# A change to a kernel

A Trainium2 kernel in raw Bass. Each change is traced through the code before it is run; then its result is given, and at the end why.

## The inputs

From the reference program:

~~~python
D_MODEL = 2048
BATCH = 1
SEQ = 256
DEPTH = 1
DEC_BATCH = 8
DEC_SEQ = 4
PAST_LEN = 2048
PAGE_SIZE = 128
HG_HEADS = 16
HG_KDIM = 128
HG_VDIM = D_MODEL // HG_HEADS
HG_CHUNK = 64
ML_HEADS = 8
ML_VDIM = D_MODEL // ML_HEADS
ML_QKDIM = ML_VDIM // 2
ML_CHUNK = 64
D_FF = ((8 * D_MODEL // 3 + 255) // 256) * 256
CONV_W = 3
EPS = 1e-6
HG_KW = HG_HEADS * HG_KDIM
HG_VW = HG_HEADS * HG_VDIM
ML_QKW = ML_HEADS * ML_QKDIM
ML_VW = ML_HEADS * ML_VDIM
IN_SPLITS = (HG_KW, HG_KW, HG_VW, HG_VW, ML_QKW, ML_QKW, ML_VW, ML_HEADS, ML_HEADS, ML_VW, D_MODEL, D_MODEL)
D_IN = sum(IN_SPLITS)
kernel_name = 'hgrn2_mlstm_convffn_adaln_step'
_drawn_inputs = setup_inputs
def setup_inputs(seed: int = 0) -> dict:
    key = jax.random.key(seed)
    ks = jax.random.split(key, 24)
    nrm = lambda k, shape, s: jax.random.normal(k, shape, jnp.float32) * s
    D = D_MODEL
    return {
        'x_prompt': nrm(ks[0], (BATCH, SEQ, D), 1.0),
        'x_sample': nrm(ks[1], (DEC_BATCH, DEC_SEQ, D), 1.0),
        'c_prompt': nrm(ks[2], (BATCH, D), 1.0),
        'c_sample': nrm(ks[3], (DEC_BATCH, D), 1.0),
        'state_hgrn': nrm(ks[4], (DEPTH, DEC_BATCH, HG_HEADS, HG_KDIM, HG_VDIM), 0.5),
        'state_mlstm_C': nrm(ks[5], (DEPTH, DEC_BATCH, ML_HEADS, ML_QKDIM, ML_VDIM), 0.5),
        'state_mlstm_n': nrm(ks[6], (DEPTH, DEC_BATCH, ML_HEADS, ML_QKDIM), 0.5),
        'state_mlstm_m': nrm(ks[7], (DEPTH, DEC_BATCH, ML_HEADS), 1.0),
        'state_conv': nrm(ks[8], (DEPTH, DEC_BATCH, CONV_W - 1, D_FF), 1.0),
        'ada_w': nrm(ks[9], (DEPTH, D, 6 * D), 0.5 * D ** -0.5),
        'ada_b': nrm(ks[10], (DEPTH, 6 * D), 0.02),
        'w_in': nrm(ks[11], (DEPTH, D, D_IN), D ** -0.5),
        'hg_lb_logits': nrm(ks[12], (DEPTH + 1, HG_KW), 0.1),
        'hg_norm_w': 1.0 + nrm(ks[13], (DEPTH, HG_VW), 0.02),
        'ml_i_bias': nrm(ks[14], (DEPTH, ML_HEADS), 0.1),
        'ml_f_bias': jnp.linspace(3.0, 6.0, ML_HEADS, dtype=jnp.float32)[None, :] + nrm(ks[15], (DEPTH, ML_HEADS), 0.1),
        'ml_norm_w': 1.0 + nrm(ks[16], (DEPTH, ML_VW), 0.02),
        'w_out': nrm(ks[17], (DEPTH, D, D), D ** -0.5),
        'conv_w': nrm(ks[18], (DEPTH, CONV_W, D_FF), CONV_W ** -0.5),
        'conv_b': nrm(ks[19], (DEPTH, D_FF), 0.02),
        'w_up': nrm(ks[20], (DEPTH, D, 2 * D_FF), D ** -0.5),
        'w_down': nrm(ks[21], (DEPTH, D_FF, D), D_FF ** -0.5),
        'final_norm_w': 1.0 + nrm(ks[22], (D,), 0.02),
    }
def setup_inputs(seed=0):
    import zlib
    import numpy as np
    out = dict(_drawn_inputs(seed))
    spreads = {}
    factors = {'hg_norm_w': 8.0, 'ml_norm_w': 8.0, 'conv_b': 8.0, 'final_norm_w': 2.829}
    for name, (base, spread) in spreads.items():
        noise = np.random.default_rng([zlib.crc32(name.encode()), seed]).standard_normal(out[name].shape)
        drawn = base * np.exp(spread * noise) if base else spread * noise
        out[name] = __import__('jax').numpy.asarray(drawn.astype(out[name].dtype))
    for name, factor in factors.items():
        out[name] = (out[name] * factor).astype(out[name].dtype)
    return out
~~~

## The kernel

This version passes the check below. Parts that the changes do not touch are left out, as marked.

~~~python
from contextlib import ExitStack
import numpy as np
import concourse.bass as bass
from concourse import mybir
F32 = mybir.dt.float32
F32R = mybir.dt.float32r
I32 = mybir.dt.int32
ALU = mybir.AluOpType
ACT = mybir.ActivationFunctionType
P = 128
D = 2048
KT = D // P
# ... lines 13 to 20 left out
HH = 16
MH = 8
# ... lines 23 to 29 left out
NEG = -1.0e30
# ... lines 31 to 36 stand in the diff
CN = 256
# ... lines 38 to 41 left out
ML_STEP = 32
S_ADA1 = 0
S_HG = S_ADA1 + 64
S_ML = S_HG + 4 * HG_STEP
S_ADA2 = S_ML + 4 * ML_STEP
S_OUT = S_ADA2 + 128
S_UP = S_OUT + 32
S_DOWN = S_UP + 22 * 8
S_END = S_DOWN + 88
Q_ADA1 = 0
Q_HG = Q_ADA1 + 8
Q_ML = Q_HG + 4 * 5
Q_ADA2 = Q_ML + 4 * 4
Q_OUT = Q_ADA2 + 16
Q_UP = Q_OUT + 4
Q_DOWN = Q_UP + 22
# ... lines 58 to 61 left out
def build(nc, x_prompt, x_sample, c_prompt, c_sample, state_hgrn, state_mlstm_C, state_mlstm_n, state_mlstm_m,
# ... lines 63 to 67 left out
    with ExitStack() as ctx:
# ... lines 69 to 83 left out
        mod = sb("mod", [P, 6 * KT, NB])
# ... lines 85 to 90 left out
        rstd = sb("rstd", [P, T])
# ... lines 92 to 126 left out
        S = sb("S", [P, 5, 4, T], stack=hg_mem)
        W = sb("W", [P, 5, 4, T], stack=hg_mem)
        lf = sb("lf", [P, T], stack=hg_mem)
        bc = sb("bc", [P, T], stack=hg_mem)
# ... lines 131 to 195 left out
        R = ctx.enter_context(nc.psum_tensor("R", [P, 4, 512], F32))
# ... lines 197 to 200 left out
        used = sem("used")
        bank_free = [sem("bank_free0"), sem("bank_free1")]
        ld_c, ld_x, ld_par, ld_conv, ld_gw, ld_gs = (sem(n) for n in ("ld_c", "ld_x", "ld_par", "ld_conv", "ld_gw", "ld_gs"))
        const = sem("const")
# ... lines 205 to 209 left out
        sc_one, md_p, md_s, xhi, xlo = (sem(n) for n in ("sc_one", "md_p", "md_s", "xhi", "xlo"))
# ... lines 211 to 213 left out
# ... lines 214 to 223 stand in the diff
        ff_conv, ff_gelu, ff_y, ff_hi, ff_lo = (sem(n) for n in ("ff_conv", "ff_gelu", "ff_y", "ff_hi", "ff_lo"))
# ... lines 225 to 229 left out
        win_v = w_in[0].rearrange("(kt p) n -> p kt n", p=P)
# ... lines 231 to 236 stand in the diff
# ... lines 237 to 254 left out
        def _(sp):
# ... lines 256 to 289 left out
            for tt in range(3):
                sp.wait_ge(y_c, 4 * (tt + 1))
                if tt < 2:
                    sp.dma_start(y_prompt[0, P * tt:P * (tt + 1), :], ytm[:, tt, :]).then_inc(st_y, 16)
                else:
                    sp.dma_start(y_sample.rearrange("b t d -> (b t) d"), ytm[0:TS, 2, :]).then_inc(st_y, 16)
            sp.wait_ge(st_y, 48)
            sp.wait_ge(st_m, 32)
            sp.wait_ge(st_n, 32)
            sp.wait_ge(st_cv[0], 32 * 6)
            sp.wait_ge(st_cv[1], 32 * 5)
            sp.wait_ge(hg["st"], 32 * HH)
            sp.wait_ge(ml["st"], 32 * MH)
            sp.wait_ge(spill_x, 16)
            sp.wait_ge(spill_1, 16)
        @block.tensor
        def _(pe):
# ... lines 307 to 309 left out
            def chunk(c, k, first, last, bank, n, hi, lo, kt0):
# ... lines 311 to 319 left out
# ... lines 320 to 326 stand in the diff
                            pe.wait_ge(xlo, xwait + s + 1)
# ... lines 328 to 333 stand in the diff
# ... lines 334 to 367 left out
            for g in range(2):
                for kt in range(KT):
                    pe.wait_ge(xlo, kt // KC + 1)
                    cols = slice(MH * g, MH * (g + 1))
                    o = R[0:MH, g, 0:T]
# ... lines 373 to 376 left out
# ... lines 377 to 383 stand in the diff
                    x.then_inc(hg["scores"], 1)
# ... lines 385 to 397 stand in the diff
                    pe.wait_ge(hg["pt"], 2 * (n + 1))
                    pe.wait_ge(hg["state"], 8 * (n + 1))
                    pe.wait_ge(hg["s0"], 16 * (n + 1))
# ... lines 401 to 414 left out
            def ml_step(j, o, n, i):
# ... lines 416 to 423 stand in the diff
# ... lines 424 to 458 left out
                if o == 8:
# ... lines 460 to 470 left out
                    for u in range(2):
# ... lines 472 to 478 stand in the diff
            stream(S_HG, 10, Q_HG, T, xh, xl)
# ... lines 480 to 487 left out
            with pe.Fori(0, 3) as i:
# ... lines 489 to 491 left out
                stream(S_HG + HG_STEP + HG_STEP * i, 10, Q_HG + 5 + 5 * i, T, xh, xl, hook)
            def hook(k):
# ... lines 494 to 500 stand in the diff
                        ml_step(j, o, 2 * i + j, i)
                stream(S_ML + ML_STEP + ML_STEP * i, 8, Q_ML + 4 + 4 * i, T, xh, xl, hook)
            def hook(k):
# ... lines 504 to 518 stand in the diff
            for s in range(KC):
                pe.wait_ge(xlo, 8 + s + 1)
            with pe.Fori(0, 22) as i:
# ... lines 522 to 536 stand in the diff
# ... lines 537 to 557 left out
        def _(act):
            A = nc.scalar.activation
            def hi(C, k):
# ... lines 561 to 568 stand in the diff
# ... lines 569 to 622 left out
            def modulate(nth, tmp, shift, scale):
                act.wait_ge(sc_one, nth)
                for g in range(4):
                    act.wait_ge(xn_done, 4 * (nth - 1) + g + 1)
# ... lines 627 to 629 left out
# ... lines 630 to 636 stand in the diff
# ... lines 637 to 639 left out
            A(r[:, 0, :], R[0:MH, 0, 0:T], ACT.Identity, bias=gb[:, 0:1]).then_inc(row_a, 1)
            A(r[:, 1, :], R[0:MH, 1, 0:T], ACT.Identity, bias=gb[:, 1:2]).then_inc(row_a, 1)
# ... lines 642 to 646 left out
            A(r[:, 4, :], r[:, 3, :], ACT.Ln, bias=onec[0:MH, 0:1]).then_inc(row_a, 1)
# ... lines 648 to 654 stand in the diff
                    hi(C, k + LEAD)
                    if k % 4 == 3:
                        b = k // 4
                        evac(S[:, b // 2, 2 * (b % 2):2 * (b % 2) + 2, :], C, k, b % 2, T)
                    if hook is not None:
                        hook(k)
            def ml_stream(C, hook):
                for k in range(ML_STEP):
                    hi(C, k + LEAD)
                    if k % 4 == 3:
                        b = k // 4
                        evac(mS[:, 2 * b:2 * b + 2, :], C, k, b % 2, T)
# ... lines 667 to 674 stand in the diff
                A(W[:, 4], S[:, 4], ACT.Sigmoid).then_inc(hg["sig"], 1)
                act.wait_ge(hg["pre"], 4 * (i + 1))
            def hg_step(j, o, n, i):
                h = n
                if o == 0:
                    act.wait_ge(hg["sig"], 4 * (i + 1))
# ... lines 681 to 687 stand in the diff
                if o == 3:
                    act.wait_ge(hg["tr"], 2 * (n + 1))
                    A(Vt[:, :, :], R[:, 1, 0:TP].rearrange("p (a b) -> p a b", a=2), ACT.Copy).then_inc(hg["tok"], 1)
                    A(Vts[:, :], R[0:TS, 1, TP:TP + P], ACT.Copy).then_inc(hg["tok"], 1)
                    A(Kt[:, :, :], R[:, 2, 0:TP].rearrange("p (a b) -> p a b", a=2), ACT.Copy).then_inc(hg["tok"], 1)
                    A(Kts[:, :], R[0:TS, 2, TP:TP + P], ACT.Copy).then_inc(hg["tok"], 1)
# ... lines 694 to 696 left out
# ... lines 697 to 708 stand in the diff
                A(mW[:, 2:4, :], mS[:, 2:4, :], ACT.Copy).then_inc(ml["sig"], 1)
# ... lines 710 to 752 left out
            def hook(k):
                for j, o in HG_AT_ML[k]:
# ... lines 755 to 761 stand in the diff
# ... lines 762 to 765 left out
            for k in range(32):
                hi(S_ADA2, k + LEAD)
                for j, o in ML_AT[k]:
# ... lines 769 to 776 stand in the diff
                for k in range(8):
                    hi(S_ADA2 + 32 + 8 * i, k + LEAD)
# ... lines 779 to 786 left out
            with act.Fori(0, 22) as i:
                C = S_UP + 8 * i
# ... lines 789 to 804 stand in the diff
                    if not isinstance(i, int) or S_DOWN + 44 * i + k + LEAD < S_END:
                        hi(S_DOWN + 44 * i, k + LEAD)
# ... lines 807 to 828 left out
        def _(dve):
# ... lines 830 to 836 left out
# ... lines 837 to 842 stand in the diff
# ... lines 843 to 859 left out
            def ada(C, q, mt, hook=None):
                for k in range(8):
# ... lines 862 to 875 stand in the diff
                    a, b = 4 * g, 4 * g + 4
                    m = 4 * (nth - 1) + g
                    TT(tmp[:, a:b, :], src[:, a:b, :], mid(rstd[:, :], 4), ALU.mult).then_inc(xn_done, 1)
# ... lines 879 to 914 left out
            def hg_step(j, o, n, i):
                h = n
                if o == 0:
# ... lines 918 to 923 left out
                    nc.vector.tensor_copy(bm[:, TP:T], bc[:, TP:T]).then_inc(hg["bm"], 1)
                if o == 1:
                    dve.wait_ge(hg["exp"], 3 * (n + 1))
                    dve.wait_ge(hg["pre"], 4 * (i + 1))
# ... lines 928 to 941 stand in the diff
                        STT(Sst[:, c, :], Sst[:, c - 1, :], dec[:, c:c + 1], R[:, 3 if c < 4 else 1, P * (c % 4):P * (c % 4 + 1)], ALU.mult, ALU.add).then_inc(hg["state"], 1)
                if o == 7:
                    dve.wait_ge(hg["us"], n + 1)
# ... lines 945 to 959 stand in the diff
                if o == 4:
# ... lines 961 to 967 left out
# ... lines 968 to 974 stand in the diff
# ... lines 975 to 977 left out
                if o == 9:
                    dve.wait_ge(ml["r"], 2 * (n + 1))
                    for v in range(2):
# ... lines 981 to 987 stand in the diff
                    TT(nnew[:, 1:NB, bass.ds(h, 1)], ndec[:, :].rearrange("p (b a) -> p b a", a=1), R[:, 1, MV + 1:MV + 1 + NS].rearrange("p (b a) -> p b a", a=1), ALU.add).then_inc(ml["c"], 1)
                if o == 11:
                    dve.wait_ge(ml["st2"], n + 1)
                    TT(C0[:, 4:8, :].rearrange("p a b -> p (a b)"), C0[:, 4:8, :].rearrange("p a b -> p (a b)"), Rf[:, 1024:2048], ALU.add).then_inc(ml["c2"], 1)
# ... lines 992 to 1001 left out
            for k in range(ML_STEP):
# ... lines 1003 to 1009 stand in the diff
                    lo(S_ML + ML_STEP + ML_STEP * i, k + LEAD)
                    for j, o in ML_AT[k]:
                        ml_step(j, o, 2 * i + j, i)
            for p in range(4):
                for k in range(8):
                    lo(S_ADA2 + 8 * p, k + LEAD)
# ... lines 1016 to 1022 stand in the diff
# ... lines 1023 to 1028 left out
            with dve.Fori(0, 4) as i:
                C = S_OUT + 8 * i
                for k in range(8):
                    lo(C, k + LEAD)
                    if k % 4 == 3:
# ... lines 1034 to 1043 stand in the diff
            dve.wait_ge(spill_1, 16)
            cb = par[:, 1, 48:92]
            cw = [par[:, 2, 0:44], par[:, 2, 44:88], par[:, 3, 0:44]]
            with dve.Fori(0, 22) as i:
                C = S_UP + 8 * i
# ... lines 1049 to 1055 stand in the diff
                            TSC(acv[:, m, 0:AB - 2], abuf[:, m, 0:AB - 2], cw[0][:, c1], cb[:, c1], ALU.mult, ALU.add).then_inc(ff_conv, 1)
# ... lines 1057 to 1068 stand in the diff
                            x.then_inc((ff_y, bank_free[1])[m], 1)
                        dve.wait_ge(ff_hi, i + 1)
                        TT(ffl[:, bass.ds(2 * i, 2), :], yb[:, :, :], ffh[:, bass.ds(2 * i, 2), :].bitcast(F32), ALU.subtract).then_inc(ff_lo, 1)
            def down(i):
                for k in range(44):
                    if not isinstance(i, int) or S_DOWN + 44 * i + k + LEAD < S_END:
                        lo(S_DOWN + 44 * i, k + LEAD)
                    if k % 11 == 10:
                        b = 4 * i + k // 11
                        kt = slice(2 * b, 2 * b + 2)
# ... lines 1079 to 1088 stand in the diff
            dve.wait_ge(rs_done, 6)
            for kt in range(KT):
                STT(yT[:, kt, :], x1f[:, kt, :], par[:, 1, 32 + kt:33 + kt], rstd[:, :], ALU.mult, ALU.mult).then_inc(y_w, 1)
# ... lines 1092 to 1095 left out
                nc.vector.tensor_copy(ytm[0:w, e // 4, 512 * (e % 4):512 * (e % 4) + 512], R[0:w, 1 + e % 3, :]).then_inc(y_c, 1)
# ... lines 1097 to 1102 stand in the diff
                ins.then_inc(const, 1)
                pool.wait_ge(const, cnt[0])
# ... lines 1105 to 1144 left out
            nc.gpsimd.memset(Vx[:, :, :, :], 0.0).then_inc(hg["zero"], 1)
# ... lines 1146 to 1152 stand in the diff
                pool.wait_ge(hg["pre"], 4 * i + 3)
                G(W[:, 3], W[:, 3], W[:, 4], ALU.mult).then_inc(hg["pre"], 1)
# ... lines 1155 to 1162 stand in the diff
                    G(seq(kh[:, 0:TP], SUB), seq(kt_[:, 0:TP], SUB), seq(e1[:, 0:TP], SUB)[:, :, SUB - 1:SUB].to_broadcast([P, NSUB, SUB]), ALU.mult).then_inc(hg["dk"], 1)
                    G(seq(kh[:, TP:T], LS), seq(kt_[:, TP:T], LS), seq(e1[:, TP:T], LS)[:, :, LS - 1:LS].to_broadcast([P, NS, LS]), ALU.mult).then_inc(hg["dk"], 1)
# ... lines 1165 to 1172 stand in the diff
                        nc.gpsimd.tensor_copy(Vx[rows_, :, u, :], Vt[rows_, :, :]).then_inc(hg["vx"], 1)
                if o == 6:
# ... lines 1175 to 1197 stand in the diff
# ... lines 1198 to 1202 left out
# ... lines 1203 to 1216 stand in the diff
# ... lines 1217 to 1220 left out
            for k in range(ML_STEP):
                for j, o in HG_AT_ML[k]:
                    hg_step(j, o, 12 + j, 3)
            pool.wait_ge(hg["st"], 32 * HH)
            with pool.Fori(0, 3) as i:
                ml_prologue(i)
                for k in range(ML_STEP):
# ... lines 1228 to 1233 left out
            pool.wait_ge(n_c, 1)
            pool.dma_start(n_p[0, 0], ntok[0:MH, :]).then_inc(st_n, 16)
            pool.dma_start(n_s[0].rearrange("b h d -> (b h) d"), ntok[MH:, :]).then_inc(st_n, 16)
            pool.wait_ge(ml["st"], 32 * MH)
            pool.dma_start(xT2[:].rearrange("p a b -> p (a b)"), xT_spill).then_inc(back_x, 16)
            nc.gpsimd.memset(sqacc[:, :, :], 0.0).then_inc(zab, 1)
# ... lines 1240 to 1246 stand in the diff
            pool.wait_ge(xlo, 12)
# ... lines 1248 to 1269 stand in the diff
# ... lines 1270 to 1296 left out
~~~

## The check

Each version is built for the chip and then run in the instruction-level simulator with its race detector on. The run must end, and the outputs must be finite and agree with the reference within bounds. A version can fail by a data race, a semaphore race, a deadlock, NaN or inf, wrong values, a read of memory that it has not written, or a refusal by the build. The simulator fills memory that was never written with NaN and refuses most reads of bytes that still belong to an earlier tile.

## Change 1, to the kernel above

~~~diff
--- before.py
+++ after.py
@@ -31,6 +31,7 @@
 ROW_WK = 16
 ROW_T = ROW_WK
 CONST_ALL = 28
+FREE = 1
 LEAD = 3
 RING = 4
 KC = 4
@@ -214,10 +215,10 @@
         st_m, st_n, st_y, st_cv = sem("st_m"), sem("st_n"), sem("st_y"), [sem("st_cv0"), sem("st_cv1")]
         hg = {n: sem("hg_" + n) for n in ("zero", "sig", "pre", "logf", "b", "bm", "exp", "qk", "dk", "scores", "tr", "pt",
                                           "tok", "vx", "u", "state", "o", "us", "sq", "scaled", "snew", "ms", "rstd",
-                                          "y", "out", "s0", "st")}
+                                          "y", "out", "s0", "st", "stored")}
         ml = {n: sem("ml_" + n) for n in ("sig", "pre", "lr", "bc", "qk", "kT", "e", "k", "arg", "d", "p", "q", "vT", "v",
                                           "vx", "num", "dn", "h", "cs", "sq", "ms", "st1", "st2", "r", "y", "c", "c2",
-                                          "out", "c0", "st")}
+                                          "out", "c0", "st", "stored")}
         n_t, n_c = sem("n_t"), sem("n_c")
         x1_m, x1_a, x1_sq, x1_acc = (sem(n) for n in ("x1_m", "x1_a", "x1_sq", "x1_acc"))
         ab_ready, ab_lead, ab_tail = sem("ab_ready"), sem("ab_lead"), sem("ab_tail")
@@ -231,6 +232,10 @@
         out_v = w_out[0].rearrange("(kt p) n -> p kt n", p=P)
         up_v = w_up[0].rearrange("(kt p) n -> p kt n", p=P)
         down_v = w_down[0].rearrange("(kt p) n -> p kt n", p=P)
+        def known(eng, x):
+            if not isinstance(x, int):
+                eng.compute_val(x)
+            return x
         def mid(a, n):
             return a.rearrange("p (a m) -> p a m", a=1).to_broadcast([a.shape[0], n, a.shape[1]])
         def rep_last(a, n):
@@ -320,7 +325,7 @@
                 x.then_inc(used, 1)
             def stream(C, blocks, q, n, hi, lo, hook=None, xwait=None, chunks=4):
                 for b in range(blocks):
-                    pe.wait_ge(bank_free[b % 2], q + b // 2)
+                    pe.wait_ge(bank_free[b % 2], q + b // 2 + FREE)
                     for s in range(chunks):
                         k = chunks * b + s
                         if xwait is not None and b == 0:
@@ -328,6 +333,8 @@
                         chunk(C + k, k, s == 0, s == chunks - 1, b % 2, n, hi, lo, KC * s)
                         if hook is not None:
                             hook(k)
+            pe.sem_inc(used, FREE)
+            pe.sem_inc(ml["bc"], FREE)
             pe.wait_ge(const, 4)
             pe.wait_ge(ld_c, 32)
             pe.wait_ge(c_silu, 1)
@@ -377,7 +384,7 @@
             def hg_step(j, o, n):
                 if o == 2:
                     pe.wait_ge(hg["qk"], 2 * (n + 1))
-                    pe.wait_ge(hg["snew"], n)
+                    pe.wait_ge(hg["snew"], n + FREE)
                     for t in range(2):
                         x = mm(R[:, 0, P * t:P * (t + 1)], kt_[:, P * t:P * (t + 1)], qt[:, P * t:P * (t + 1)], start=True, stop=True)
                     x = mm(R[0:TS, 0, TP:T], kt_[:, TP:T], qt[:, TP:T], start=True, stop=True)
@@ -385,13 +392,13 @@
                     for dst, src, s in ((1, W[:, 2, j, :], 0), (2, kh, 1)):
                         if s:
                             pe.wait_ge(hg["dk"], 4 * (n + 1))
-                            pe.wait_ge(hg["y"], n)
+                            pe.wait_ge(hg["y"], n + FREE)
                         for t in range(2):
                             tr(R[:, dst, P * t:P * (t + 1)], src[:, P * t:P * (t + 1)])
                         tr(R[0:TS, dst, TP:TP + P], src[:, TP:T]).then_inc(hg["tr"], 1)
                 if o == 4:
                     pe.wait_ge(hg["vx"], 5 * (n + 1))
-                    pe.wait_ge(hg["rstd"], 2 * n)
+                    pe.wait_ge(hg["rstd"], 2 * n + FREE)
                     for t, bank in ((0, 3), (1, 1)):
                         mm(R[:, bank, :], Kt[:, t, :], Vx[:, t].rearrange("p a b -> p (a b)"), start=True, stop=True).then_inc(hg["u"], 1)
                 if o == 6:
@@ -416,8 +423,8 @@
                 q, k = mW[:, j, :], mW[:, 2 + j, :]
                 if o == 1:
                     pe.wait_ge(ml["lr"], n + 1)
-                    pe.wait_ge(ml["c2"], n)
-                    pe.wait_ge(ml["c"], 4 * n)
+                    pe.wait_ge(ml["c2"], n + FREE)
+                    pe.wait_ge(ml["c"], 4 * n + FREE)
                     mm(Rf[:, 0:512], ones8[:, :], mLR[:, 0:512], start=True, stop=True)
                     mm(Rf[:, 512:LRW], ones8[:, :], mLR[:, 512:LRW], start=True, stop=True).then_inc(ml["bc"], 1)
                     pe.wait_ge(ml["sig"], 4 * (i + 1))
@@ -472,7 +479,7 @@
                         x = mm(R[:, 2 + u, :], mK[0:TS, 2, :], mVx[:, 2 * u:2 * u + 2, :].rearrange("p a b -> p (a b)"), start=True, stop=True)
                     x.then_inc(ml["st1"], 1)
                 if o == 10:
-                    pe.wait_ge(ml["c"], 4 * (n + 1))
+                    pe.wait_ge(ml["c"], 4 * (n + 1) + FREE)
                     for u in range(2):
                         x = mm(R[:, 2 + u, :], mK[0:TS, 2, :], mVx[:, 4 + 2 * u:6 + 2 * u, :].rearrange("p a b -> p (a b)"), start=True, stop=True)
                     x.then_inc(ml["st2"], 1)
@@ -494,7 +501,7 @@
                 for j, o in HG_AT_ML[k]:
                     hg_step(j, o, 12 + j)
             stream(S_ML, 8, Q_ML, T, xh, xl, hook)
-            pe.wait_ge(hg["out"], HH)
+            pe.wait_ge(hg["out"], HH + FREE)
             with pe.Fori(0, 3) as i:
                 def hook(k):
                     for j, o in ML_AT[k]:
@@ -504,15 +511,15 @@
                 for j, o in ML_AT[k]:
                     ml_step(j, o, 6 + j, 3)
             stream(S_ADA2, 8, Q_ADA2, NBP, ch, cl, hook)
-            pe.wait_ge(ml["c"], 4 * MH)
-            pe.wait_ge(ml["c2"], MH)
+            pe.wait_ge(ml["c"], 4 * MH + FREE)
+            pe.wait_ge(ml["c2"], MH + FREE)
             nc.tensor.transpose(R[0:NB * MH, 1, 0:P], nnew[:].rearrange("p a b -> p (a b)"), ident[:, :]).then_inc(n_t, 1)
             with pe.Fori(0, 12) as i:
                 stream(S_ADA2 + 32 + 8 * i, 2, Q_ADA2 + 4 + i, NBP, ch, cl)
             pe.wait_ge(xlo, 8)
             with pe.Fori(0, 4) as i:
                 stream(S_OUT + 8 * i, 2, Q_OUT + i, T, xh, xl)
-            pe.wait_ge(x1_acc, 4)
+            pe.wait_ge(x1_acc, 4 + FREE)
             for t in range(4):
                 x = mm(R[:, 0, 0:T], ones[:, :], sqacc[:, t, :], start=t == 0, stop=t == 3)
             x.then_inc(ms_done, 1)
@@ -522,15 +529,15 @@
                 stream(S_UP + 8 * i, 2, Q_UP + i, T, xh, xl)
             def down(i, g0=None):
                 for u in range(4):
-                    pe.wait_ge(bank_free[u % 2], Q_DOWN + 2 * i + u // 2)
+                    pe.wait_ge(bank_free[u % 2], Q_DOWN + 2 * i + u // 2 + FREE)
                     for s in range(11):
                         k = 11 * u + s
                         if isinstance(i, int) and u == 0:
-                            pe.wait_ge(ff_lo, 2 * (s + 1))
+                            pe.wait_ge(ff_lo, 2 * (s + 1) + FREE)
                         chunk(S_DOWN + 44 * i + k, k, s == 0, s == 10, u % 2, T, ffh, ffl, KC * s)
                         if i == 0 and k % 2 == 0 and k < 22:
                             g = k // 2
-                            pe.wait_ge(ab_tail, 44)
+                            pe.wait_ge(ab_tail, 44 + FREE)
                             if g >= 2:
                                 pe.wait_ge(tl_c, g - 1)
                             for t in range(4):
@@ -561,8 +568,9 @@
                 s = k % RING
                 act.wait_ge(landed[s], C * 4 + 16 * (k // RING + 1))
                 if not isinstance(C, int) or C + k >= RING:
-                    act.wait_ge(used, C + k - (RING - 1))
+                    act.wait_ge(used, C + k - (RING - 1) + FREE)
                 A(whi[:, s], raw[:, s], ACT.Copy).then_inc(hi_done, 1)
+            act.sem_inc(hg["rstd"], FREE)
             act.dma_start(ctm[0:1, :], c_prompt).then_inc(ld_c, 16)
             act.dma_start(ctm[1:NB, :], c_sample).then_inc(ld_c, 16)
             for t in range(2):
@@ -630,7 +638,7 @@
                     act.wait_ge(md_p, 4 * (nth - 1) + g + 1)
                     act.wait_ge(md_s, 2 * (4 * (nth - 1) + g + 1))
                     if g == 0 and nth == 2:
-                        act.wait_ge(used, S_UP)
+                        act.wait_ge(used, S_UP + FREE)
                     A(xh[:, 4 * g:4 * g + 4, :], tmp[:, 4 * g:4 * g + 4, :], ACT.Copy).then_inc(xhi, 1)
             modulate(1, merged, 0, KT)
             r = merged[0:MH]
@@ -648,7 +656,7 @@
             act.wait_ge(row_d, ROW_WK)
             A(r[:, 13, :], r[:, 12, :], ACT.Exp).then_inc(row_a, 1)
             def evac(dst, C, k, par_, n):
-                act.wait_ge(used, C + k + 1)
+                act.wait_ge(used, C + k + 1 + FREE)
                 A(dst, ps[:, par_, :, 0:n], ACT.Copy).then_inc(bank_free[par_], 1)
             def hg_stream(C, hook=None):
                 for k in range(HG_STEP):
@@ -667,8 +675,8 @@
                     hook(k)
             def hg_prologue(i):
                 for p in range(2):
-                    act.wait_ge(bank_free[p], Q_HG + 5 * (i + 1))
-                act.wait_ge(hg["out"], 4 * i)
+                    act.wait_ge(bank_free[p], Q_HG + 5 * (i + 1) + FREE)
+                act.wait_ge(hg["out"], 4 * i + FREE)
                 A(W[:, 1], S[:, 1], ACT.Sigmoid, scale=-1.0).then_inc(hg["sig"], 1)
                 A(W[:, 0], S[:, 0], ACT.Sigmoid).then_inc(hg["sig"], 1)
                 A(W[:, 3], S[:, 3], ACT.Sigmoid).then_inc(hg["sig"], 1)
@@ -681,7 +689,7 @@
                     A(lf[:, :], W[:, 1, j, :], ACT.Ln, bias=onec[:, 0:1], scale=lbc[:, 0, bass.ds(h, 1)]).then_inc(hg["logf"], 1)
                 if o == 1:
                     act.wait_ge(hg["bm"], 2 * (n + 1))
-                    act.wait_ge(hg["out"], n)
+                    act.wait_ge(hg["out"], n + FREE)
                     A(e1[:, :], bm[:, :], ACT.Exp).then_inc(hg["exp"], 1)
                     A(e2[:, :], bm[:, :], ACT.Exp, scale=-1.0).then_inc(hg["exp"], 1)
                     A(er[:, :], seq(bc[:, 0:TP], SUB)[:, :, SUB // 2 - 1], ACT.Exp).then_inc(hg["exp"], 1)
@@ -697,12 +705,12 @@
                 if o == 8:
                     act.wait_ge(hg["ms"], n + 1)
                     A(bc[:, :], R[:, 3, 0:T], ACT.Ln, bias=epsc[:, 0:1], scale=1.0 / P).then_inc(hg["rstd"], 1)
-                    act.wait_ge(hg["rstd"], 2 * n + 1)
+                    act.wait_ge(hg["rstd"], 2 * n + 1 + FREE)
                     A(e2[:, :], bc[:, :], ACT.Exp, scale=-0.5).then_inc(hg["rstd"], 1)
             def ml_prologue(i):
                 for p in range(2):
-                    act.wait_ge(bank_free[p], Q_ML + 4 * (i + 1))
-                act.wait_ge(ml["out"], 4 * i)
+                    act.wait_ge(bank_free[p], Q_ML + 4 * (i + 1) + FREE)
+                act.wait_ge(ml["out"], 4 * i + FREE)
                 A(mW[:, 8:12, :], mS[:, 8:12, :], ACT.Sigmoid).then_inc(ml["sig"], 1)
                 A(mS[:, 12:16, :], mS[:, 12:16, :], ACT.Sigmoid).then_inc(ml["sig"], 1)
                 A(mW[:, 0:2, :], mS[:, 0:2, :], ACT.Copy, scale=HSC).then_inc(ml["sig"], 1)
@@ -755,7 +763,7 @@
                     hg_step(j, o, 12 + j, 3)
             hg_prologue(3)
             ml_stream(S_ML, hook)
-            act.wait_ge(hg["out"], HH)
+            act.wait_ge(hg["out"], HH + FREE)
             with act.Fori(0, 3) as i:
                 def hook(k):
                     for j, o in ML_AT[k]:
@@ -769,8 +777,8 @@
                     ml_step(j, o, 6 + j, 3)
             act.wait_ge(n_t, 1)
             A(ntok[:, :], R[0:NB * MH, 1, 0:P], ACT.Copy).then_inc(n_c, 1)
-            act.wait_ge(ml["out"], 2 * MH)
-            act.wait_ge(used, S_ADA2)
+            act.wait_ge(ml["out"], 2 * MH + FREE)
+            act.wait_ge(used, S_ADA2 + FREE)
             for g in range(4):
                 A(xh[:, 4 * g:4 * g + 4, :], merged[:, 4 * g:4 * g + 4, :], ACT.Copy).then_inc(xhi, 1)
             with act.Fori(0, 12) as i:
@@ -789,16 +797,16 @@
                 for k in range(8):
                     hi(C, k + LEAD)
                     if k == 3:
-                        act.wait_ge(used, C + 4)
-                        act.wait_ge(ff_conv, 6 * i)
-                        act.wait_ge(ab_tail, 2 * i)
+                        act.wait_ge(used, C + 4 + FREE)
+                        act.wait_ge(ff_conv, 6 * i + FREE)
+                        act.wait_ge(ab_tail, 2 * i + FREE)
                         A(abuf[:, :, 2:2 + TP], ps[:, 0, :, 0:TP], ACT.Copy).then_inc(ab_ready, 1)
                         A(seq3(abuf[:, :, 2 + TP:AB], 2 + LS)[:, :, :, 2:2 + LS], seq3(ps[:, 0, :, TP:T], LS), ACT.Copy).then_inc(bank_free[0], 1)
                     if k == 5:
-                        act.wait_ge(ff_conv, 6 * (i + 1))
+                        act.wait_ge(ff_conv, 6 * (i + 1) + FREE)
                         A(acv[:, :, 0:AB - 2], acv[:, :, 0:AB - 2], ACT.Gelu).then_inc(ff_gelu, 1)
                     if k == 7:
-                        act.wait_ge(bank_free[1], Q_UP + i + 1)
+                        act.wait_ge(bank_free[1], Q_UP + i + 1 + FREE)
                         A(ffh[:, bass.ds(2 * i, 2), :], yb[:, :, :], ACT.Copy).then_inc(ff_hi, 1)
             def down(i):
                 for k in range(44):
@@ -837,6 +845,8 @@
             dve.wait_ge(c_zero, 2)
             dve.wait_ge(c_hi, 1)
             TT(cl[:, :, 0:NB], R[:, 3, 0:KT * NB].rearrange("p (k b) -> p k b", b=NB), ch[:, :, 0:NB].bitcast(F32), ALU.subtract).then_inc(c_lo, 1)
+            for s in (bank_free[0], bank_free[1], hg["snew"], hg["y"], ml["c"], ml["c2"], ff_conv, ff_lo):
+                dve.sem_inc(s, FREE)
             for k in range(LEAD):
                 lo(0, k)
             dve.wait_ge(par_c, 1)
@@ -862,14 +872,14 @@
                     lo(C, k + LEAD)
                     if k % 4 == 3:
                         b = k // 4
-                        dve.wait_ge(used, C + k + 1)
+                        dve.wait_ge(used, C + k + 1 + FREE)
                         TT(mod[:, bass.ds(mt + 2 * b, 2), :], ps[:, b, :, 0:NB], rep_last(bias_row[:, bass.ds(mt + 2 * b, 2)], NB), ALU.add).then_inc(bank_free[b], 1)
             with dve.Fori(0, 8) as i:
                 ada(S_ADA1 + 8 * i, i, 4 * i)
             def modulate(nth, src, tmp, shift, scale):
                 dve.wait_ge(rs_done, 2 * nth)
                 for p in range(2):
-                    dve.wait_ge(bank_free[p], 8 if nth == 1 else Q_OUT)
+                    dve.wait_ge(bank_free[p], (Q_HG if nth == 1 else Q_OUT) + FREE)
                 TSC(mod[:, scale:scale + KT, :], mod[:, scale:scale + KT, :], 1.0, None, ALU.add).then_inc(sc_one, 1)
                 dve.wait_ge(sc_one, nth)
                 for g in range(4):
@@ -928,14 +938,15 @@
                     STT(qt[:, :], W[:, 0, j, :], HSC, e1[:, :], ALU.mult, ALU.mult).then_inc(hg["qk"], 1)
                     STT(kt_[:, :], W[:, 1, j, :], lbc[:, 1, bass.ds(h, 1)], e2[:, :], ALU.mult, ALU.mult).then_inc(hg["qk"], 1)
                 if o == 3:
+                    count = known(dve, n + 1)
                     dve.wait_ge(const, CONST_ALL)
-                    dve.wait_ge(hg["scores"], n + 1)
+                    dve.wait_ge(hg["scores"], count)
                     nc.vector.copy_predicated(PT[:, :, :], mid(hmask[:, :], 2), R[:, 0, 0:TP].rearrange("p (a b) -> p a b", a=2)).then_inc(hg["pt"], 1)
                     nc.vector.copy_predicated(PTs[:, :], hmask_s[:, :], R[0:TS, 0, TP:T]).then_inc(hg["pt"], 1)
                 if o == 5:
                     dve.wait_ge(hg["u"], 2 * (n + 1))
                     dve.wait_ge(hg["dk"], 4 * (n + 1))
-                    dve.wait_ge(hg["st"], 32 * n)
+                    dve.wait_ge(hg["stored"], n + FREE)
                     nc.vector.tensor_copy(Sst[:, 0, :], R[:, 3, 0:P]).then_inc(hg["state"], 1)
                     for c in range(1, NSUB):
                         dve.wait_ge(hg["state"], 8 * n + c)
@@ -945,15 +956,15 @@
                     dve.wait_ge(hg["scaled"], n + 1)
                     TT(S0[:].rearrange("p a b -> p (a b)"), S0[:].rearrange("p a b -> p (a b)"), Rf[:, 0:1024], ALU.add).then_inc(hg["snew"], 1)
                 if o == 8:
-                    dve.wait_ge(hg["rstd"], 2 * (n + 1))
+                    dve.wait_ge(hg["rstd"], 2 * (n + 1) + FREE)
                     STT(e1[:, :], R[:, 2, 0:T], par[:, 1, bass.ds(h, 1)], e2[:, :], ALU.mult, ALU.mult).then_inc(hg["y"], 1)
             def ml_step(j, o, n, i):
                 h = n
                 if o == 0:
-                    dve.wait_ge(ml["bc"], n)
+                    dve.wait_ge(ml["bc"], n + FREE)
                     TSC(mLR[:, :], LR[:, :], ident[0:MH, bass.ds(h, 1)], None, ALU.mult).then_inc(ml["lr"], 1)
                 if o == 2:
-                    dve.wait_ge(ml["bc"], n + 1)
+                    dve.wait_ge(ml["bc"], n + 1 + FREE)
                     TT(arg[:, 0:TP], R[:, 0, 0:TP], amask[:, :], ALU.add).then_inc(ml["arg"], 1)
                     TT(arg[:, TP:3 * P], R[:, 0, P:TP], amask[:, 0:P], ALU.add).then_inc(ml["arg"], 1)
                     TT(arg[0:TS, 3 * P:3 * P + TS], R[0:TS, 0, TP:T], amask_s[:, :], ALU.add).then_inc(ml["arg"], 1)
@@ -968,7 +979,7 @@
                     TT(seq(qn[:, :], LS), seq(qi[:, :], LS), n0v[:, :, bass.ds(h, 1)].to_broadcast([P, NS, LS]), ALU.mult).then_inc(ml["q"], 1)
                 if o == 7:
                     dve.wait_ge(ml["dn"], n + 1)
-                    dve.wait_ge(ml["out"], 2 * n)
+                    dve.wait_ge(ml["out"], 2 * n + FREE)
                     TT(dn[:, :], dn[:, :], em[:, :], ALU.max).then_inc(ml["h"], 1)
                     dve.wait_ge(ml["h"], 4 * n + 1)
                     nc.vector.reciprocal(dn[:, :], dn[:, :]).then_inc(ml["h"], 1)
@@ -981,7 +992,7 @@
                         STT(hh[:, v, :], hh[:, v, :], mlw[:, v, bass.ds(h, 1)], dn[:, :], ALU.mult, ALU.mult).then_inc(ml["y"], 1)
                     dve.wait_ge(ml["st1"], n + 1)
                     dve.wait_ge(ml["cs"], 2 * (n + 1))
-                    dve.wait_ge(ml["st"], 32 * n)
+                    dve.wait_ge(ml["stored"], n + FREE)
                     TT(C0[:, 0:4, :].rearrange("p a b -> p (a b)"), C0[:, 0:4, :].rearrange("p a b -> p (a b)"), Rf[:, 1024:2048], ALU.add).then_inc(ml["c"], 1)
                     nc.vector.tensor_copy(Cp[:, :], R[:, 1, 0:MV]).then_inc(ml["c"], 1)
                     nc.vector.tensor_copy(nnew[:, 0, bass.ds(h, 1)], R[:, 1, MV:MV + 1]).then_inc(ml["c"], 1)
@@ -1003,7 +1014,7 @@
                 lo(S_ML, k + LEAD)
                 for j, o in HG_AT_ML[k]:
                     hg_step(j, o, 12 + j, 3)
-            dve.wait_ge(hg["out"], HH)
+            dve.wait_ge(hg["out"], HH + FREE)
             dve.wait_ge(hg["st"], 32 * HH)
             with dve.Fori(0, 3) as i:
                 for k in range(ML_STEP):
@@ -1016,7 +1027,7 @@
                     if k % 4 == 3:
                         b = k // 4
                         mt = 32 + 4 * p + 2 * b
-                        dve.wait_ge(used, S_ADA2 + 8 * p + k + 1)
+                        dve.wait_ge(used, S_ADA2 + 8 * p + k + 1 + FREE)
                         TT(mod[:, mt:mt + 2, :], ps[:, b, :, 0:NB], rep_last(bias_row[:, mt:mt + 2], NB), ALU.add).then_inc(bank_free[b], 1)
                     for j, o in ML_AT[8 * p + k]:
                         ml_step(j, o, 6 + j, 3)
@@ -1034,10 +1045,10 @@
                         b = k // 4
                         kt = bass.ds(4 * i + 2 * b, 2)
                         g1 = mod[:, bass.ds(2 * KT + 4 * i + 2 * b, 2), :]
-                        dve.wait_ge(used, C + k + 1)
+                        dve.wait_ge(used, C + k + 1 + FREE)
                         TT(mixo[:, kt, 0:TP], ps[:, b, :, 0:TP], g1[:, :, 0:1].to_broadcast([P, 2, TP]), ALU.mult).then_inc(x1_m, 1)
                         TT(seq3(mixo[:, kt, TP:T], LS), seq3(ps[:, b, :, TP:T], LS), rep3(g1[:, :, 1:NB], LS), ALU.mult).then_inc(bank_free[b], 1)
-                        dve.wait_ge(bank_free[b], Q_OUT + i + 1)
+                        dve.wait_ge(bank_free[b], Q_OUT + i + 1 + FREE)
                         TT(xT2[:, kt, :], xT2[:, kt, :], mixo[:, kt, :], ALU.add).then_inc(x1_a, 1)
             modulate(2, xT2, mixo, 3 * KT, 4 * KT)
             dve.wait_ge(zab, 2)
@@ -1049,7 +1060,7 @@
                 for k in range(8):
                     lo(C, k + LEAD)
                     if k == 4:
-                        dve.wait_ge(bank_free[0], Q_UP + i + 1)
+                        dve.wait_ge(bank_free[0], Q_UP + i + 1 + FREE)
                         dve.wait_ge(ab_lead, i + 1)
                         for m in range(2):
                             c1 = bass.ds(2 * i + m, 1)
@@ -1057,12 +1068,12 @@
                         for w in (1, 2):
                             for m in range(2):
                                 c1 = bass.ds(2 * i + m, 1)
-                                dve.wait_ge(ff_conv, 6 * i + 2 * (w - 1) + m + 1)
+                                dve.wait_ge(ff_conv, 6 * i + 2 * (w - 1) + m + 1 + FREE)
                                 STT(acv[:, m, 0:AB - 2], abuf[:, m, w:w + AB - 2], cw[w][:, c1], acv[:, m, 0:AB - 2], ALU.mult, ALU.add).then_inc(ff_conv, 1)
                     if k == 7:
-                        dve.wait_ge(used, C + 8)
+                        dve.wait_ge(used, C + 8 + FREE)
                         dve.wait_ge(ff_gelu, i + 1)
-                        dve.wait_ge(ff_lo, i)
+                        dve.wait_ge(ff_lo, i + FREE)
                         TT(yb[:, :, 0:TP], acv[:, :, 0:TP], ps[:, 1, :, 0:TP], ALU.mult).then_inc(ff_y, 1)
                         for m in range(2):
                             x = TT(seq(yb[:, m, TP:T], LS), seq(acv[:, m, 2 + TP:AB], 2 + LS)[:, :, 0:LS], seq(ps[:, 1, m, TP:T], LS), ALU.mult)
@@ -1079,10 +1090,10 @@
                         g2 = mod[:, 5 * KT + 2 * b:5 * KT + 2 * b + 2, :]
                         if b == 0:
                             dve.wait_ge(back_1, 16)
-                        dve.wait_ge(used, S_DOWN + 44 * i + k + 1)
+                        dve.wait_ge(used, S_DOWN + 44 * i + k + 1 + FREE)
                         TT(dno[:, kt, 0:TP], ps[:, b % 2, :, 0:TP], g2[:, :, 0:1].to_broadcast([P, 2, TP]), ALU.mult).then_inc(x2_m, 1)
                         TT(seq3(dno[:, kt, TP:T], LS), seq3(ps[:, b % 2, :, TP:T], LS), rep3(g2[:, :, 1:NB], LS), ALU.mult).then_inc(bank_free[b % 2], 1)
-                        dve.wait_ge(bank_free[b % 2], Q_DOWN + b // 2 + 1)
+                        dve.wait_ge(bank_free[b % 2], Q_DOWN + b // 2 + 1 + FREE)
                         TT(x1f[:, kt, :], x1f[:, kt, :], dno[:, kt, :], ALU.add).then_inc(x2_a, 1)
             down(0)
             down(1)
@@ -1097,6 +1108,8 @@
         @block.gpsimd
         def _(pool):
             G, SEL = nc.gpsimd.tensor_tensor, nc.gpsimd.affine_select
+            for s in (hg["out"], hg["stored"], ml["out"], ml["stored"], x1_acc, ab_tail):
+                pool.sem_inc(s, FREE)
             cnt = [0]
             def cst_(ins):
                 cnt[0] += 1
@@ -1146,7 +1159,7 @@
             pool.wait_ge(hg["zero"], 3)
             def hg_prologue(i):
                 pool.wait_ge(hg["sig"], 4 * (i + 1))
-                pool.wait_ge(hg["out"], 4 * i)
+                pool.wait_ge(hg["out"], 4 * i + FREE)
                 G(W[:, 0], W[:, 0], S[:, 0], ALU.mult).then_inc(hg["pre"], 1)
                 nc.gpsimd.tensor_copy(W[:, 2], S[:, 2]).then_inc(hg["pre"], 1)
                 G(W[:, 3], W[:, 3], S[:, 3], ALU.mult).then_inc(hg["pre"], 1)
@@ -1155,8 +1168,6 @@
             def hg_step(j, o, n, i):
                 h = n
                 if o == 0:
-                    pool.wait_ge(const, CONST_ALL)
-                    pool.wait_ge(hg["st"], 32 * n)
                     pool.dma_start(S0[:, :, :], state_hgrn[0].rearrange("b h k v -> h k b v")[bass.ds(h, 1)].rearrange("o k b v -> (o k) b v")).then_inc(hg["s0"], 16)
                 if o == 1:
                     pool.wait_ge(hg["qk"], 2 * (n + 1))
@@ -1165,8 +1176,9 @@
                     G(seq(qs[:, :], SUB), seq(qt[:, 0:TP], SUB), rep_last(er[:, :], SUB), ALU.mult).then_inc(hg["dk"], 1)
                     G(dec[:, :], er[:, :], seq(e1[:, 0:TP], SUB)[:, :, SUB - 1], ALU.mult).then_inc(hg["dk"], 1)
                 if o == 3:
+                    count = known(pool, 4 * (n + 1))
                     pool.wait_ge(const, CONST_ALL)
-                    pool.wait_ge(hg["tok"], 4 * (n + 1))
+                    pool.wait_ge(hg["tok"], count)
                     G(Vxs[:, :, :], mid(Vts[:, :], NS), rep_last(bmask[:, :], P), ALU.mult).then_inc(hg["vx"], 1)
                     for u in range(4):
                         rows_ = slice(SUB * u, SUB * (u + 1))
@@ -1175,23 +1187,25 @@
                     pool.wait_ge(hg["o"], n + 1)
                     G(S0[:, :, :], S0[:, :, :], seq(e1[:, TP:T], LS)[:, :, LS - 1:LS].to_broadcast([P, NS, P]), ALU.mult).then_inc(hg["scaled"], 1)
                 if o == 9:
-                    pool.wait_ge(hg["y"], n + 1)
+                    pool.wait_ge(hg["y"], n + 1 + FREE)
                     G(merged[:, bass.ds(h, 1), :].rearrange("p a b -> p (a b)"), e1[:, :], W[:, 3, j, :], ALU.mult).then_inc(hg["out"], 1)
+                    count = known(pool, n + 1 + FREE)
                     pool.wait_ge(const, CONST_ALL)
-                    pool.wait_ge(hg["snew"], n + 1)
+                    pool.wait_ge(hg["snew"], count)
                     pool.dma_start(hg_s[0].rearrange("b h k v -> h k b v")[bass.ds(h, 1)].rearrange("o k b v -> (o k) b v"), S0[:, :, :]).then_inc(hg["st"], 16)
                     pool.dma_start(hg_p[0, 0, bass.ds(h, 1)].rearrange("o k v -> (o k) v"), Sst[:, NSUB - 1, :]).then_inc(hg["st"], 16)
+                    pool.wait_ge(hg["st"], 32 * (n + 1))
+                    pool.sem_inc(hg["stored"], 1)
             def ml_prologue(i):
+                count = known(pool, 4 * (i + 1))
                 pool.wait_ge(const, CONST_ALL)
-                pool.wait_ge(ml["sig"], 4 * (i + 1))
-                pool.wait_ge(ml["out"], 4 * i)
+                pool.wait_ge(ml["sig"], count)
+                pool.wait_ge(ml["out"], 4 * i + FREE)
                 G(mW[:, 8:12, :], mW[:, 8:12, :], mS[:, 12:16, :], ALU.mult).then_inc(ml["pre"], 1)
                 nc.gpsimd.tensor_copy(mW[:, 4:8, :], mS[:, 4:8, :]).then_inc(ml["pre"], 1)
             def ml_step(j, o, n, i):
                 h = n
                 if o == 0:
-                    pool.wait_ge(const, CONST_ALL)
-                    pool.wait_ge(ml["st"], 32 * n)
                     pool.dma_start(C0[:, :, :], state_mlstm_C[0].rearrange("b h k v -> h k b v")[bass.ds(h, 1)].rearrange("o k b v -> (o k) b v")).then_inc(ml["c0"], 16)
                 if o == 5:
                     pool.wait_ge(ml["v"], 2 * (n + 1))
@@ -1203,14 +1217,17 @@
                 if o == 10:
                     pool.wait_ge(ml["y"], 2 * (n + 1))
                     G(hh[:, :, :], hh[:, :, :], mW[:, 8 + 2 * j:10 + 2 * j, :], ALU.mult).then_inc(ml["out"], 1)
-                    pool.wait_ge(ml["out"], 2 * n + 1)
+                    pool.wait_ge(ml["out"], 2 * n + 1 + FREE)
                     mg = merged[:, bass.ds(2 * h, 2), :]
                     G(mg, mg, hh[:, :, :], ALU.add).then_inc(ml["out"], 1)
                 if o == 11:
+                    count = known(pool, n + 1 + FREE)
                     pool.wait_ge(const, CONST_ALL)
-                    pool.wait_ge(ml["c2"], n + 1)
+                    pool.wait_ge(ml["c2"], count)
                     pool.dma_start(C_s[0].rearrange("b h k v -> h k b v")[bass.ds(h, 1)].rearrange("o k b v -> (o k) b v"), C0[:, :, :]).then_inc(ml["st"], 16)
                     pool.dma_start(C_p[0, 0, bass.ds(h, 1)].rearrange("o k v -> (o k) v"), Cp[:, :]).then_inc(ml["st"], 16)
+                    pool.wait_ge(ml["st"], 32 * (n + 1))
+                    pool.sem_inc(ml["stored"], 1)
             n0v = par[:, 3, 44:108].rearrange("p (b h) -> p b h", h=MH)
             with pool.Fori(0, 3) as i:
                 hg_prologue(i)
@@ -1240,7 +1257,7 @@
             pool.wait_ge(zab, 1)
             with pool.Fori(0, 4) as i:
                 pool.wait_ge(x1_sq, i + 1)
-                pool.wait_ge(x1_acc, i)
+                pool.wait_ge(x1_acc, i + FREE)
                 G(sqacc[:, :, :], sqacc[:, :, :], mixo[:, bass.ds(4 * i, 4), :], ALU.add).then_inc(x1_acc, 1)
             pool.wait_ge(x1_a, 8)
             pool.dma_start(x1_spill, xT2[:].rearrange("p a b -> p (a b)")).then_inc(spill_1, 16)
@@ -1248,22 +1265,24 @@
             pool.wait_ge(st_n, 32)
             nc.gpsimd.memset(abuf[:, :, 0:2], 0.0).then_inc(zab, 1)
             with pool.Fori(0, 22) as i:
+                count = known(pool, 6 * i + FREE)
                 pool.wait_ge(const, CONST_ALL)
-                pool.wait_ge(ff_conv, 6 * i)
+                pool.wait_ge(ff_conv, count)
                 leads = seq3(abuf[:, :, 2 + TP:AB], 2 + LS)
-                pool.wait_ge(ab_tail, 2 * i)
+                pool.wait_ge(ab_tail, 2 * i + FREE)
                 for m in range(2):
                     x = nc.gpsimd.tensor_copy(seq(abuf[:, m, 2 + TP:AB], 2 + LS)[:, :, 0:2], cst[:, bass.ds(2 * i + m, 1), :].rearrange("p o (b j) -> p (o b) j", j=2))
                 x.then_inc(ab_lead, 1)
+                count = known(pool, Q_UP + i + 1 + FREE)
                 pool.wait_ge(const, CONST_ALL)
-                pool.wait_ge(bank_free[0], Q_UP + i + 1)
+                pool.wait_ge(bank_free[0], count)
                 nc.gpsimd.tensor_copy(tails[:, bass.ds(2 * i, 2), 0:2], abuf[:, :, TP:TP + 2]).then_inc(ab_tail, 1)
                 for m in range(2):
                     x = nc.gpsimd.tensor_copy(tails[:, bass.ds(2 * i + m, 1), 2:].rearrange("p o (b j) -> p (o b) j", j=2), seq(abuf[:, m, 2 + TP:AB], 2 + LS)[:, :, LS:LS + 2])
                 x.then_inc(ab_tail, 1)
-            pool.wait_ge(used, S_DOWN)
+            pool.wait_ge(used, S_DOWN + FREE)
             pool.dma_start(x1f[:].rearrange("p a b -> p (a b)"), x1_spill).then_inc(back_1, 16)
-            pool.wait_ge(ff_lo, 22)
+            pool.wait_ge(ff_lo, 22 + FREE)
             nc.gpsimd.memset(sqf[:, :, :], 0.0).then_inc(zab, 1)
             pool.wait_ge(zab, 3)
             for b in range(8):
~~~

### Trace

1. The hunks in order.
- `FREE = 1`; two new semaphores, `hg["stored"]` and `ml["stored"]`; helper `known`, which calls `eng.compute_val(x)` when `x` is not an int.
- PE: `stream` waits for `bank_free` with +FREE. `pe.sem_inc` raises `used` and `ml["bc"]`. +FREE goes on `hg["snew"]`, `hg["y"]`, `hg["rstd"]`, `hg["out"]`, `ml["c"]`, `ml["c2"]`, `x1_acc`, `ff_lo`, `ab_tail`.
- ACT: `act.sem_inc(hg["rstd"], FREE)`. +FREE goes on `used`, `bank_free`, `hg["out"]`, `ml["out"]`, `hg["rstd"]`, `ff_conv`, `ab_tail`.
- DVE: eight `sem_inc`s (`bank_free[0]`, `bank_free[1]`, `snew`, `y`, `c`, `c2`, `ff_conv`, `ff_lo`). +FREE goes on waits; `8` becomes `Q_HG`; the waits for `hg["st"]` and `ml["st"]` before `Sst`, `C0` and `Cp` become `stored`.
- Pool: six `sem_inc`s (`hg["out"]`, `ml["out"]`, both `stored`, `x1_acc`, `ab_tail`). The `const` and `st` waits before the `S0` and `C0` loads go. A wait for `st` and a `sem_inc` of `stored` follow the stores. `known` precedes some `const` waits.
- No buffer, bank or shape changes.

2. Which semaphores carry the offset: `used`, `ml["bc"]`; `hg["rstd"]`; `bank_free` x2, `hg["snew"]`, `hg["y"]`, `ml["c"]`, `ml["c2"]`, `ff_conv`, `ff_lo`; `hg["out"]`, both `stored`, `ml["out"]`, `x1_acc`, `ab_tail`. That is 17 semaphores, each raised by 1 once, outside any `Fori`. A printed wait on one of them without +FREE would pass one count early; a +FREE on any other would stall.

3. Is a printed wait missed? Printed unshifted waits are on `const`, `ld_c`, `c_silu`, `xlo`, `pt`, `state`, `s0`, `qk`, `dk`, `vx`, `lr`, `sig`, `pre`, `tr`, `ms`, `us`, `dn`, `h`, `r`, `st1`, `st2`, `cs`, `st`, `exp`, `bm`, `tok`, `o`, `v`, `scores`, `u`, `zab`, `spill_*`, `back_1`, `ab_lead`, `ff_gelu`, `ff_hi`, `x1_sq`, `x1_a`, `n_t`, `n_c`, `tl_c`, `rs_done`. None is in the list of 17. The converse also holds: every printed +FREE sits on a listed semaphore. Some waits lie in left-out lines (part of `ml_step` on PE, ACT and DVE, and SP's loads); those cannot be checked.

4. `bank_free`, by numbers. First block: `pe.wait_ge(bank_free[0], 0 + 0 + FREE)` needs 1. The raise stands on DVE after the `TT(cl…)` that waits for `c_hi`. Can this be a cycle? The `cl` subtraction reads `R[:, 3]`, filled by PE work that comes before the streams, after `ld_c` and `c_silu`. DVE's printed wait just before it is `c_hi`, from ACT, whose `hi` waits only for `used` once `C + k >= RING`. DVE's `sem_inc` comes before its first `lo(0, k)`, so nothing the stream produces is needed first. No cycle in the printed lines.
Second trip of ADA1: needs 2 for bank 0; DVE's `TT(mod…)` gives the second count. After 8 trips the value is 9 and the first HG block needs `Q_HG + FREE` = 9. HG evacuates blocks 0, 2, 4, 6, 8 in bank 0: 14; `hg_prologue(0)` waits for 8 + 5 + 1 = 14. Last: down trip 1 waits for Q_DOWN + 2 + 1 + 1 at u = 2, against Q_DOWN + 3 releases plus the raise. Equal.

5. Increments of `bank_free` come from DVE and ACT. Could an ACT increment meet a wait in place of DVE's raise? The first ACT `evac` needs `used` at S_HG + 4 + 1, so PE has already passed waits for 9, which count DVE's raise and eight releases. Ordered. In UP, ACT releases bank 0 and DVE bank 1, each one per trip.

6. `used`: PE raises it ahead of its first matmul. ACT at C + k = 4 waits for 4 - 3 + 1 = 2, meaning one chunk done, which frees slot 0 in a ring of 4. At evacuation of k = 3 DVE waits for 5: four chunks done. Last down chunk: S_DOWN + 44 + 43 + 1 + 1. Matches. The raise is a sequencer instruction ahead of the counted matmuls; a sequencer increment is no completion signal for earlier engine work, as the Trainium skill's PSUM page warns. Does any raise pretend to signal work? The starting ones stand for "free at the start", which has no producer, so nothing is lost. DVE's follows the `cl` instruction, but PE's need for `cl` belongs to `c_lo`, which is attached to that instruction itself.

7. `hg["rstd"]`: ACT raises 1, then two increments per head. PE at o = 4 waits 2n + 1; for n = 0 that is the raise, for n = 1 three: both of head 0. ACT's own wait 2n + 2 is met only after the first `Ln` of head n. DVE waits 2n + 3. Exact.

8. `stored`. Pool issues both stores with `hg["st"]` += 32, then `pool.wait_ge(hg["st"], 32 * (n + 1))` and `pool.sem_inc(hg["stored"], 1)`. This increment is of the sort that the warning concerns, but it follows a wait for the full DMA count, and the Trainium skill's DMA page says that the full 16 per DMA means all data landed. Two DMAs share the semaphore, but the wait asks for the sum with none later in flight, so neither can stand in for the other. DVE at o = 5 waits `n + FREE`: n = 0 passes on the raise, n = 1 needs the first store done, n = 15 needs 16. `Sst` is thus overwritten only after its store.

9. Removed waits at Pool's o = 0: `hg["st"] >= 32 * n` protected the `S0` load against the store of head n - 1. Does the new wait in o = 9 come before o = 0 of the next head? The schedule tables are left out. In the passing code, Pool itself issued the stores of head n - 1, and waited for them at o = 0 of head n; had o = 9 stood later on Pool, that wait could never end. So o = 9 precedes, and Pool's new wait there covers the load. The same argument holds for `C0`, with o = 11. The removed `const` wait concerns constants that the load neither reads nor writes.

10. Can Pool's longer stall at o = 9 or o = 11 close a cycle? It waits only for stores already issued, whose inputs were waited for through `hg["snew"]` (n + 2 with the raise: head n done) or `ml["c2"]`. Those DMAs depend on no later instruction. Only delay results.

11. ML: DVE o = 0 needs `ml["bc"]` n + 1, o = 2 needs n + 2. PE o = 10 needs 4n + 5, against four `ml["c"]` increments per head plus the raise. `ml["out"]`: two per head; the second `G` waits 2n + 2, after the raise, 2n and the first. `ml_prologue(i)`: 4i + 1. End: ACT 17, PE 33 and 9. All reachable.

12. FFN: `ff_conv` six per trip: DVE w = 1, m = 0 waits 6i + 2, w = 2, m = 1 waits 6i + 5, ACT's Gelu 6i + 7. Trip 0 of ACT's copy waits 1 and 1. `ab_tail` ends at 45, which PE expects. `ff_lo`: trip 21 gives 23; Pool and PE's s = 10 ask 23. `x1_acc` ends at 5, as PE asks.

13. `known` returns the same `x`; the following wait still uses that count, and `const` at 28 is already reached, so the wait between is harmless. `count` is bound immediately before each use, and inside each trip. That `compute_val` exists on an engine is not shown by any line; it is taken as a builder call.

14. No printed wait is early, unreachable or ambiguous. The riskiest new access is the `S0` load with its store wait removed, closed by `pool.wait_ge(hg["st"], 32 * (n + 1))` on the same queue. What remains is a wait in a left-out line or the builder call. The forecast is a pass.

Verdict before the run: it passes the check (chance of passing: 84 in 100).

### Result

The version passed the check.

## Why change 1 passed

A near version failed with a data race:

~~~text
RaceCondition: Single-core race (core 0)
READ(mod) without proper synchronization with prior op WRITE(mod) which is DVE instruction #95, but this READ is only synchronized with DVE instructions through #91.
Prior Instruction I-12395 : DVE TensorTensor out=[dt.float32@mod_set:R[DVE_tmp_12406][[864, 128], [1, 18]]] in=[dt.float32@ps_set+1024:[[2048, 128], [512, 2], [1, 9]], dt.float32@par_set:R[DVE_tmp_12400][[512, 128], [1, 2], [0, 9]]] op=AluOpType.add  update:S[bank_free1]++1
[cut]
~~~

From that version to this one (the hunks that bear on the fault; 17 others are left out):

~~~diff
--- before.py
+++ after.py
@@ -876,5 +880,5 @@
                 dve.wait_ge(rs_done, 2 * nth)
                 for p in range(2):
-                    dve.wait_ge(bank_free[p], 8 if nth == 1 else Q_OUT + FREE)
+                    dve.wait_ge(bank_free[p], (Q_HG if nth == 1 else Q_OUT) + FREE)
                 TSC(mod[:, scale:scale + KT, :], mod[:, scale:scale + KT, :], 1.0, None, ALU.add).then_inc(sc_one, 1)
                 dve.wait_ge(sc_one, nth)
~~~

The easiest place to break is `modulate(1, …)`. DVE now raises each `bank_free` by 1, and ADA1's eight trips give eight releases per bank, so the count reaches 9. `dve.wait_ge(bank_free[p], (Q_HG if nth == 1 else Q_OUT) + FREE)` asks for 8 + 1 = 9, hence all eight writes of `mod` per bank.

The near version kept a bare `8` there. That count is met by the raise and seven releases, so the eighth release was not waited for. Its message names that kind of write: a DVE add into `mod` with `update:S[bank_free1]++1`, and a READ synchronized only through DVE #91 against #95. The reader is not printed. It is likely the `TSC` on `mod[:, scale:scale + KT, :]`: with `scale` = KT it covers columns 16 to 31, and the last ADA1 trip writes columns 30 and 31 in bank 1.

The rule comes from the code and the message: a count raised at the start must be raised at every wait that stands for completed work. The Trainium skill's VectorE page adds that DVE program order alone does not make a read after a write safe. The other printed waits on raised semaphores carry +FREE.

On a chip. No chip run of this version is shown, and a pass in the simulator leaves that open.

The trace in hindsight. The forecast was right. Steps 2 and 3 decided it: a raised semaphore with an unshifted wait passes one count early, and none is printed. Step 4 reached 9 after eight trips but did not test `modulate`, the near version's actual fault; step 14 ranked the `S0` load above it.
False: step 4, "whose `hi` waits only for `used`": `hi` also waits for `landed[s]`. False: step 3, "Printed unshifted waits are on" its list: `landed`, `sc_one`, `xn_done`, `md_p`, `md_s` and `scaled`, among others, are missing; none is raised, so its conclusion holds.
Step 9 inferred the order, with the schedule tables left out, from the fact that the earlier code's wait on Pool could end, and step 13 left `compute_val` open; the pass settles that it builds, and that no left-out wait failed in this run.

To carry over. When a change starts a semaphore's count at a nonzero value, list every wait on it, literal counts included, and recount how many real increments each still demands; one unshifted wait can release a reader before the last write.
